# A change to a kernel

A Trainium2 kernel in raw Bass. Each change is traced through the code before it is run; then its result is given, and at the end why.

## The inputs

From the reference program:

~~~python
D_MODEL = 1024
BATCH = 1
SEQ = 256
DEPTH = 2
CTX_LEN = 256
GRID_W = 64
HEAD_DIM = 64
MIX_W = D_MODEL
A_HEADS = D_MODEL // (4 * HEAD_DIM)
A_DK = HEAD_DIM // 2
A_DV = HEAD_DIM
A_W = A_HEADS * HEAD_DIM
B_HEADS = 3 * D_MODEL // (8 * HEAD_DIM)
B_KV_HEADS = 2
B_W = B_HEADS * HEAD_DIM
B_KV_W = B_KV_HEADS * HEAD_DIM
C_HEADS = 3 * D_MODEL // (8 * HEAD_DIM)
C_W = C_HEADS * HEAD_DIM
WIN_H = 8
WIN_W = 16
Q_BLOCK = 128
ROPE_THETA = 10000.0
EPS = 1e-6
SPLIT_SIZES = (A_W, A_W, A_W, A_W, B_W, B_KV_W, B_KV_W, B_W, C_W, C_W, C_W, C_W)
IN_W = sum(SPLIT_SIZES)
N_MIXERS = 2
RMS_EPS = 1e-6
LN_EPS = 1e-5
GMLP_EXPAND = 2
GMLP_WIDTH = GMLP_EXPAND * D_MODEL
GMLP_CHUNK = 128
GMLP_GROUPS = 8
GMLP_GROUP_WIDTH = GMLP_WIDTH // GMLP_GROUPS
HEADS_PER_GROUP = D_MODEL // HEAD_DIM
DILATED_GROUPS = ((128, 1), (512, 4), (2048, 16))
N_DIL_GROUPS = len(DILATED_GROUPS)
ATTN_WIDTH = HEADS_PER_GROUP * HEAD_DIM
ATTN_BLOCK = 128
N_A_LAYERS = (DEPTH + 1) // 2
def setup_inputs(seed=0):
    out = dict(first_inputs(seed))
    for name, value in second_inputs(seed + 1).items():
        if name != "x":
            out[name + "_2"] = value
    return out
def setup_inputs(seed=0):
    import zlib
    import numpy as np
    out = dict(_drawn_inputs(seed))
    spreads = {}
    factors = {'norm_g': 4.282,
     'b_ada': 4.317,
     'diff_q_norm': 8.0,
     'diff_k_norm': 8.0,
     'lambda_q1': 5.256,
     'lambda_k1': 7.892,
     'lambda_q2': 8.0,
     'lambda_k2': 8.0,
     'diff_subln': 6.096,
     'gqa_q_norm': 8.0,
     'gqa_k_norm': 8.0,
     'nat_q_norm': 8.0,
     'nat_k_norm': 8.0,
     'nat_rpb': 8.0,
     'a_ln_b_2': 30.265,
     'norm_post_2': 4.885,
     'a_ln_g_2': 8.0,
     'a_b_s_2': 4.253}
    for name, (base, spread) in spreads.items():
        noise = np.random.default_rng([zlib.crc32(name.encode()), seed]).standard_normal(out[name].shape)
        drawn = base * np.exp(spread * noise) if base else spread * noise
        out[name] = jnp.asarray(drawn.astype(out[name].dtype))
    for name, factor in factors.items():
        out[name] = (out[name] * factor).astype(out[name].dtype)
    return out
~~~

## The kernel

This version passes the check below. Parts that the changes do not touch are left out, as marked.

~~~python
import math
from contextlib import ExitStack
import numpy as np
import concourse.bass as bass
from concourse import mybir
F32 = mybir.dt.float32
F32R = mybir.dt.float32r
ALU = mybir.AluOpType
ACT = mybir.ActivationFunctionType
AX = mybir.AxisListType.X
P = 128
D = 1024
SEQ = 256
KT = D // P
NC = 512
HD = 64
A_HEADS, B_HEADS, B_KV, C_HEADS = 4, 6, 2, 6
EPS = 1e-6
LN_EPS = 1e-5
NEG = -1e30
GRID_W, WIN_H, WIN_W = 64, 8, 16
RPB_W = 2 * WIN_W - 1
BIAS_W = GRID_W + 2 * WIN_W
# ... lines 24 to 26 left out
RPB_LINES = 7
# ... lines 28 to 33 left out
X_TILES, CTX_TILES = (0, 1), (2, 3)
ALL_TILES = X_TILES + CTX_TILES
IN1_CTX = {0: (256, 256), 1: (0, 256), 2: (256, 256), 3: (0, 256), 4: (256, 256), 5: (0, 512), 6: (0, 256)}
PROJ = {
    "in0": (7, 8), "out0": (2, 8), "in1": (7, 8), "out1": (2, 8),
    "gin": (12, 8), "gout": (2, 16), "din": (20, 8), "dout": (2, 8),
}
DIN_COLS = [2 * i for i in range(9)] + [18, 19] + [2 * i + 1 for i in range(9)]
GIN_COLS = [4, 5, 6, 7, 0, 1, 2, 3, 8, 9, 10, 11]
FOLLOWING = {"out0": "in1", "out1": "gin", "gout": "din", "dout": None}
BIAS_ROWS_AT = [(1, 1), (1, 2), (1, 3), (2, 0), (2, 1), (2, 2), (3, 0), (3, 1)]
# ... lines 45 to 51 stand in the diff
    return IN1_CTX[c] if ph == "in1" and tt in CTX_TILES else (0, NC)
def pieces_of(ph):
    return [(ph, c, pair) for c in range(PROJ[ph][0]) for pair in range(PROJ[ph][1] // 2)]
# ... lines 55 to 77 left out
CHUNK_HEADS = {
# ... lines 79 to 84 left out
CHUNK_VALUES = {1: (0, 256, 0), 3: (0, 128, 256), 5: (256, 256, 384), 6: (0, 128, 640)}
CHUNK_GATES = {1: (256, 256, 0), 3: (128, 384, 256), 6: (128, 384, 640)}
V_W = 768
GAIN_AT = {"A": (0, 32), "B": (64, 128), "C": (192, 256)}
SUBLN_AT = 320
def kept_columns(ph, c, tt, col, n):
    lo, w = columns_of(ph, c, tt)
    if ph == "in1" and tt in CTX_TILES:
        need = {0: (256, 512), 1: (0, 256), 2: (384, 512), 3: (0, 128), 4: (384, 512), 5: (0, 512), 6: (0, 128)}[c]
        lo, hi = need
    else:
        hi = lo + w
    a, b = max(lo, col), min(hi, col + n)
    return (a, b - a) if b > a else None
# ... lines 99 to 123 left out
    if ph in FIRST_SCORES:
# ... lines 125 to 135 left out
    tts = ALL_TILES if layer == 0 else X_TILES
    for i, tt in enumerate(tts):
# ... lines 138 to 153 left out
    def at(self, key):
        assert key not in self.found, (self.name, key)
        self.value += self.step
        self.found[key] = self.value
        return self.sem, self.step
    def seen(self, key):
        if self.known is None:
            return self.sem, self.step
        return self.sem, self.known[self.name][key]
def first_then_second_block(nc, a, out, known):
    counts = {}
    with ExitStack() as ctx:
        def sb(name, shape, dt=F32):
            return ctx.enter_context(nc.sbuf_tensor(name, shape, dt))
# ... lines 168 to 175 left out
        h_hi = sb("h_hi", [P, 4096], F32R)
        h_lo = sb("h_lo", [P, 4096], F32R)
        work = sb("work", [P, WORK_W])
        stage = sb("stage", [P, STAGE_W])
        ident = sb("ident", [P, P])
        gains = sb("gains", [P, 2, 384])
        base_tab = sb("base_tab", [P, 2, 3, 48])
        tabs = sb("tabs", [P, 2 * 2 * 2 * 96])
        win_mask = sb("win_mask", [P, GRID_W])
        cols = sb("cols", [P, ROWS])
        cvec = sb("cvec", [P, KT, 2])
# ... lines 187 to 193 stand in the diff
            names = " ".join("abcd"[:len(shape)])
            return v.rearrange(f"p ({names}) -> p {names}", **{k: s for k, s in zip("abcd", shape)}) if len(shape) > 1 else v
# ... lines 196 to 219 left out
        def st(at, n):
            return stage[:, at:at + n]
        heads = [st(512 * i, 512) for i in range(4)]
        swapped = [st(2048, 512), st(2560, 512)]
        sq = st(2560, 512)
        probs = [st(3072 + 512 * i, 512) for i in range(4)]
        pT = [st(5120 + 512 * i, 512) for i in range(2)]
        probs2 = [st(3072, 768), st(3840, 768), gains[:, :, :].rearrange("p l c -> p (l c)")]
        pT2 = [st(4608 + 768 * i, 768) for i in range(2)]
        xn = [st(1024 * i, 1024) for i in range(2)]
        vt = [st(2048 + 1024 * i, 1024) for i in range(2)]
        first_xn = [st(1024 * i, 1024) for i in range(4)]
        junk = st(4096, 512)
        silu_z = [st(2048 + 512 * i, 512) for i in range(4)]
        out_part = [st(5120, 512), st(5632, 512)]
        rows = stage[0:ROWS, 4608:4608 + P]
        lam = st(4832, 256).rearrange("p (f l d) -> p f l d", f=4, l=2)
# ... lines 237 to 242 stand in the diff
            return sm(HEAD_SS + 16 * s, n)
        def rs_of(s, n):
            return sm(HEAD_RS + 16 * s, n)
        def tab(tt, q, which, at, d):
            at += ((tt * 2 + q) * 2 + which) * 96
            return tabs[:, at:at + d]
        landed = [sem(f"landed{i}", 16) for i in range(RAW)]
        start_loads = {n: sem(f"loaded_{n}", 16) for n in (
            "rows", "x", "ctx", "tab", "mask", "gains", "lambdas", "rpb", "gate_bias", "bias", "ln", "ws",
# ... lines 252 to 254 left out
        setup_v, setup_p, setup_a, setup_t = sem("setup_v"), sem("setup_p"), sem("setup_a"), sem("setup_t")
# ... lines 256 to 265 left out
        head_sq, head_sum, head_rstd = sem("head_sq"), sem("head_sum"), sem("head_rstd")
        head_scaled, rope_a, rope_b = sem("head_scaled"), sem("rope_a"), sem("rope_b")
        heads_made, heads_turned = sem("heads_made"), sem("heads_turned")
        values_kept = sem("values_kept")
        tabs_made = sem("tabs_made")
# ... lines 271 to 275 left out
        bias_masked = sem("bias_masked")
        stats, ln_v, ln_p, spatial, gated = sem("stats"), sem("ln_v"), sem("ln_p"), sem("spatial"), sem("gated")
# ... lines 278 to 284 stand in the diff
            return ada_vector.seen((*p, 1, ada_whos(*p[:2])[-1]))
        bank_for, last_in_bank = {}, {}
# ... lines 287 to 292 left out
        def bank_of(*use):
            return banks[bank_for[use]]
        def freed(use):
# ... lines 296 to 298 left out
            if kind == "norm":
                _, ph, tt, half = use
# ... lines 301 to 357 left out
        def head_span(ph, c, tt):
            if ph in ("in0", "in1") and c in CHUNK_HEADS:
                parts = [kept_columns(ph, c, tt, s[0], s[1]) for s in CHUNK_HEADS[c]]
                parts = [q for q in parts if q]
                return parts[0][0], sum(q[1] for q in parts)
            if ph == "din" and DIN_COLS[c] < 18 and (DIN_COLS[c] // 2) % 3 < 2:
                return 0, NC
            return None
# ... lines 366 to 370 left out
        for layer in range(2):
# ... lines 372 to 482 left out
        def _(pe):
# ... lines 484 to 556 left out
            def product(ph, c, p, k, tt):
# ... lines 558 to 567 left out
                lo, w = columns_of(ph, c, tt)
# ... lines 569 to 581 left out
            def head_turn(ph, c, tt):
                span = head_span(ph, c, tt)
                if span is None:
                    return
                pe.wait_ge(*made_heads((ph, c, tt)))
                bank = take(pe, TURN_BANK, "heads", ph, c, tt)
                t = heads[turn_slot(ph, c, tt)]
                for i in range(span[0] // P, (span[0] + span[1]) // P):
                    mm = pe.transpose(bank[:, i * P:(i + 1) * P], t[:, i * P:(i + 1) * P], ident[:, :])
                mm.then_inc(*tpose.at(("heads", ph, c, tt)))
            def project(ph, between=None, after_piece=None, chunk0=0):
                tts = tiles_of(ph)
                pairs = PROJ[ph][1] // 2
                for c in range(chunk0, PROJ[ph][0]):
# ... lines 596 to 613 left out
                    for n, p in enumerate(pieces):
                        if p in ending:
                            continue
                        weights(p)
                        if len(tts) == 4 and n in (0, pairs - 1):
# ... lines 619 to 626 stand in the diff
                            ada_total(*ADA_READY[p])
                        if after_piece:
                            after_piece((p, 1))
# ... lines 630 to 640 left out
                        between(c)
            def by_half(ph, c, p, n, after_piece):
                tts = tiles_of(ph)
# ... lines 644 to 652 stand in the diff
                for tt, p in work:
                    if tt == 0:
                        weights(p)
                    for k in range(2):
                        product(f"out{layer}", 0, p, k, tt)
            def attention1(layer):
# ... lines 659 to 663 left out
                def score(u, i):
                    _, qt, kind, h = u
                    k0 = 0 if qt in X_TILES else 256
                    c = {"A": 0, "B": 2, "C": 5}[kind]
                    if h == 0 and qt == 0:
                        for cc in ([4, 5] if kind == "C" else [c]):
                            for tt in ALL_TILES:
                                pe.wait_ge(*heads_turned.seen((ph, cc, tt)))
                    for m in range(2 if kind == "A" else 1):
# ... lines 673 to 676 left out
                        if kind == "A":
                            col = (2 * h + m) * 32
# ... lines 679 to 686 left out
                def turn(i):
                    u = units[i]
                    pe.wait_ge(*(weighed.seen(u) if u[2] == "A" else exps.seen((layer, prob_at[(u, 0)]))))
# ... lines 690 to 694 left out
                def attend(i):
                    u = units[i]
                    _, qt, kind, h = u
# ... lines 698 to 703 left out
                    vcol, _ = value_columns(kind, h)
# ... lines 705 to 879 left out
        def _(act):
# ... lines 881 to 894 left out
            def norm_tile(ph, tt):
                bias = ph in ("in0", "in1")
# ... lines 897 to 902 left out
                for i in range(4):
                    kt = 4 + i
                    who = 0 if tt in X_TILES else 1
                    ins = act.activation(v[:, kt * P:(kt + 1) * P], bank_of("norm", ph, tt, 1)[:, i * P:(i + 1) * P],
                                         ACT.Identity, scale=norm_scale(ph, kt, who),
                                         bias=ada_cols[:, kt, who:who + 1] if bias else 0.0)
# ... lines 909 to 935 left out
            def process_in(ph, c, beside, turned):
                for tt in tiles_of(ph):
# ... lines 938 to 944 left out
                    if c in CHUNK_VALUES:
                        col, n, place = CHUNK_VALUES[c]
                        steps.append((vals[:, tt, place:place + n], bank[:, col:col + n], ACT.Copy))
                    if c in CHUNK_GATES:
                        col, n, place = CHUNK_GATES[c]
                        if kept_columns(ph, c, tt, col, n):
                            steps.append((gate[:, tt, place:place + n], bank[:, col:col + n], ACT.Silu))
                    if span:
                        before = step_before(u, 4)
                        if before:
                            act.wait_ge(*tpose.seen(("heads", *before)))
# ... lines 956 to 967 left out
            def square_heads(ph, c, k):
                if ph == "din" or c < 0 or k >= len(tiles_of(ph)):
# ... lines 970 to 972 left out
                if span:
                    before = step_before(u, 1)
                    if before:
                        act.wait_ge(*head_sum.seen(before))
                    act.wait_ge(*values_kept.seen(u))
                    a_, b_ = span[0], span[0] + span[1]
                    act.activation(sq[:, a_:b_], heads[u[2]][:, a_:b_], ACT.Square).then_inc(*head_sq.at(u))
            def turned_heads(ph, c, tt):
                span = head_span(ph, c, tt)
                if not span:
                    return
                act.wait_ge(*tpose.seen(("heads", ph, c, tt)))
                t0, n = span[0] // P, span[1] // P
                if ph == "din":
                    col = DIN_COLS[c]
                    tile0 = (col // 6) * 16 + ((col // 2) % 3) * 8 + (col % 2) * 4
                    dst = dqkT
# ... lines 990 to 995 stand in the diff
            def project(ph, process, after_piece=None, turns=None):
                pairs = PROJ[ph][1] // 2
                tts = tiles_of(ph)
                limit = SPLIT_AT[(ph, 0, 0)] + PROJ[ph][0] * pairs if ph == "in0" else len(SPLITS)
                for c in range(PROJ[ph][0] - (1 if FOLLOWING.get(ph) and pairs <= SPLIT else 0)):
                    for n in range(pairs):
# ... lines 1002 to 1009 stand in the diff
                            square_heads(ph, c - 1, n + 2)
                        if turns:
# ... lines 1012 to 1019 stand in the diff
                                process(ph, c)
# ... lines 1021 to 1027 stand in the diff
                            after_piece((p, 1))
            def attention1(layer):
                units = units_of(layer)
                fill = fill_of(layer)
                n_use = [0]
                def expo(u):
                    _, qt, kind, h = u
                    k0 = 0 if qt in X_TILES else 256
                    for m in range(2 if kind == "A" else 1):
# ... lines 1037 to 1045 left out
                        if kind == "C" and qt in X_TILES:
                            act.activation(probs[slot][:, 0:256], probs[slot][:, 0:256], ACT.Exp, scale=-1.0,
                                           bias=nm_col(u, m), accum_out=zc[0])
# ... lines 1049 to 1053 left out
                def keep_turned(i):
# ... lines 1055 to 1059 left out
                    act.activation(pT[i % 2][:, k0:512], bank_of("pT", u)[:, k0:512], ACT.Copy).then_inc(*pT_a.at(u))
# ... lines 1061 to 1104 left out
            def first_scale(tt, half):
# ... lines 1106 to 1110 left out
                for i in range(4):
                    kt = 4 * half + i
                    ins = act.activation(first_vt[half][1][:, i * P:(i + 1) * P], bank_of("norm", "in0", tt, half)[:, i * P:(i + 1) * P],
# ... lines 1114 to 1202 left out
            def dil_exp(i):
                n = DIL * P * (dil_unit(i)[0] + 1)
                act.wait_ge(*row_max.seen(("dil", i)))
                act.activation(probs2[i % 3][:, 0:n], probs2[i % 3][:, 0:n], ACT.Exp, scale=-1.0,
                               bias=sm(DNM + i % 4), accum_out=sm(DZ + i % 4)).then_inc(*exps.at(("dil", i)))
            def dil_keep(i):
                qt = dil_unit(i)[0]
                for part in range(qt + 1):
# ... lines 1211 to 1213 left out
                    lo, n = (512, 256) if part else (0, 512 if qt else 384)
# ... lines 1215 to 1230 left out
        def _(pool):
# ... lines 1232 to 1238 left out
            def power(out_ap, in_ap, n, scale, eps, done, key):
                pool.tensor_scalar(out_ap, in_ap, scale, eps, ALU.mult, ALU.add).then_inc(*means.at((done.name, key)))
                pool.wait_ge(*means.seen((done.name, key)))
                pool.tensor_tensor(out_ap, out_ap, half.broadcast_to([P, n]), ALU.pow).then_inc(*done.at(key))
# ... lines 1243 to 1250 left out
            pool.dma_start(base_tab[:, :, :, :], a["rope_1"].rearrange("(t p) a d -> p t a d", p=P)).then_inc(*start_loads["tab"].at(0))
            pool.dma_start(win_mask[:, :], a["window"]).then_inc(*start_loads["mask"].at(0))
            for layer in range(2):
                for name, col, n in (("diff_q_norm", 0, 32), ("diff_k_norm", 32, 32), ("gqa_q_norm", 64, 64),
                                     ("gqa_k_norm", 128, 64), ("nat_q_norm", 192, 64), ("nat_k_norm", 256, 64),
                                     ("diff_subln", SUBLN_AT, 64)):
                    pool.dma_start(gains[:, layer, col:col + n], a[name][layer:layer + 1, :].broadcast_to([P, n])) \
                        .then_inc(*start_loads["gains"].at((layer, name)))
# ... lines 1259 to 1262 left out
            def bias_rows(k):
# ... lines 1264 to 1274 left out
                pool.tensor_copy(to, rpb_lines.unsqueeze(1).broadcast_to([BIAS_LINES, SKEW_ROWS, RPB_W])).then_inc(*setup_p.at(("skewed", k)))
# ... lines 1276 to 1278 left out
            def load_bias(layer):
                for i in range(2):
                    pool.wait_ge(*bias_out[i].seen(GRID_W // SKEW_ROWS - 2 + i))
                for b in range(2):
                    for h in range(C_HEADS):
                        line = (layer * C_HEADS + h) * RPB_LINES + 1 - b
                        src = a["bias"][line:line + 6, :, WIN_W:WIN_W + GRID_W].rearrange("m q k -> q m k")
                        pool.dma_start(nat_bias[b * GRID_W:(b + 1) * GRID_W, h, :, :], src) \
                            .then_inc(*start_loads["bias"].at((layer, b, h)))
            def mask_bias(layer):
                pool.wait_ge(*start_loads["bias"].seen((layer, 1, C_HEADS - 1)))
                pool.wait_ge(*start_loads["mask"].seen(0))
                for h in range(C_HEADS):
                    ins = pool.tensor_tensor(nat_bias[:, h, :, :], nat_bias[:, h, :, :],
                                             win_mask[:, :].unsqueeze(1).broadcast_to([P, 6, GRID_W]), ALU.add)
                ins.then_inc(*bias_masked.at(layer))
            def make_tabs(layer):
                pool.wait_ge(*start_loads["tab"].seen(0))
                pool.wait_ge(*setup_v.seen("q_gains"))
                for tt in range(2):
                    for q in range(2):
                        for at, d, g in ((0, 32, 0), (32, 64, 64)):
                            g = gains[:, layer, g + q * d:g + (q + 1) * d]
                            o1, o2 = tab(tt, q, 0, at, d), tab(tt, q, 1, at, d)
                            h = d // 2
                            cos, sin, minus_sin = (base_tab[:, tt, i, at // 2:at // 2 + h] for i in range(3))
                            pool.tensor_tensor(o1.rearrange("p (a h) -> p a h", a=2), g.rearrange("p (a h) -> p a h", a=2),
                                               cos.unsqueeze(1).broadcast_to([P, 2, h]), ALU.mult)
                            pool.tensor_tensor(o2[:, 0:h], minus_sin, g[:, h:d], ALU.mult)
                            ins = pool.tensor_tensor(o2[:, h:d], sin, g[:, 0:h], ALU.mult)
                ins.then_inc(*tabs_made.at(layer))
            def process_in(ph, c, stages):
                tts = tiles_of(ph)
# ... lines 1312 to 1318 stand in the diff
                            pool.wait_ge(*heads_made.seen((ph, c, 0)))
                        for col, w, d, name, q in CHUNK_HEADS[c]:
# ... lines 1321 to 1332 stand in the diff
                        process_in(ph, c - 1, (n + 2,))
                        if n == 3:
                            process_in(ph, c, (0, 1))
                        if ph == "in0" and (c, n) in BIAS_ROWS_AT:
                            bias_rows(BIAS_ROWS_AT.index((c, n)))
                        if (ph, c, n) == ("in0", 3, 3):
                            load_bias(0)
            def diff_norm(layer):
                for qt in (ALL_TILES if layer == 0 else X_TILES):
                    pool.wait_ge(*y_made.seen((layer, qt, "A", A_HEADS - 1)))
                    pool.wait_ge(*diff_sum.seen((layer, qt, A_HEADS - 1)))
                    power(sm(DIFF_RS + 4 * qt, 4), sm(DIFF_SS + 4 * qt, 4), 4, 1.0 / HD, EPS, diff_rstd, (layer, qt))
                    y = gate[:, qt, 0:256].rearrange("p (h d) -> p h d", d=HD)
                    sub = gains[:, layer, SUBLN_AT:SUBLN_AT + HD].unsqueeze(1).broadcast_to([P, A_HEADS, HD])
                    pool.tensor_tensor(y, y, sub, ALU.mult).then_inc(*diff_normed.at((layer, qt, "gain")))
                    pool.wait_ge(*diff_normed.seen((layer, qt, "gain")))
                    pool.wait_ge(*diff_rstd.seen((layer, qt)))
                    pool.tensor_tensor(y, y, sm(DIFF_RS + 4 * qt, 4).unsqueeze(2).broadcast_to([P, A_HEADS, HD]), ALU.mult) \
                        .then_inc(*diff_normed.at((layer, qt)))
            make_tabs(0)
# ... lines 1353 to 1359 stand in the diff
            mask_bias(1)
            norm("in1")
# ... lines 1362 to 1366 left out
            pool.dma_start(ln_gb[:, 0, :], a["a_ln_g_2"].broadcast_to([P, GMLP])).then_inc(*start_loads["ln"].at(0))
            pool.dma_start(ln_gb[:, 1, :], a["a_ln_b_2"].broadcast_to([P, GMLP])).then_inc(*start_loads["ln"].at(1))
            pool.dma_start(post_gain, a["norm_post_2"][0:1, :].broadcast_to([P, D])).then_inc(*start_loads["post"].at(0))
# ... lines 1370 to 1375 left out
            for tt in X_TILES:
# ... lines 1377 to 1379 left out
                pool.tensor_tensor(gv[:, tt, :], gv[:, tt, :], ln_gb[:, 1, :], ALU.add).then_inc(*ln_p.at(tt))
# ... lines 1381 to 1392 left out
            pool.dma_start(post_gain, a["norm_post_2"][1:2, :].broadcast_to([P, D])).then_inc(*start_loads["post"].at(1))
            for c in range(20):
                for tt in X_TILES:
                    u = ("din", c, tt)
                    if head_span(*u):
                        pool.wait_ge(*dil_rope.seen(u))
                        t = heads[turn_slot(*u)]
                        pool.tensor_tensor(t, t, swapped[tt], ALU.add).then_inc(*dil_heads_made.at(u))
            post("dout")
        @block.vector
        def _(dve):
# ... lines 1404 to 1451 left out
            def norm_tile(ph, tt):
                bias = ph in ("in0", "in1")
# ... lines 1454 to 1458 left out
                for i in range(4):
                    src, dst = bank_of("norm", ph, tt, 0)[:, i * P:(i + 1) * P], v[:, i * P:(i + 1) * P]
                    if bias:
                        ins = dve.tensor_scalar(dst, src, norm_scale(ph, i, who), ada_cols[:, i, who:who + 1], ALU.mult, ALU.add)
                    else:
                        ins = dve.tensor_scalar(dst, src, norm_scale(ph, i, who), None, ALU.mult)
                ins.then_inc(*scaled_v.at((ph, tt)))
# ... lines 1466 to 1497 left out
            def project(ph, process, after_piece=None):
                pairs = PROJ[ph][1] // 2
                limit = SPLIT_AT[(ph, 0, 0)] + PROJ[ph][0] * pairs if ph == "in0" else len(SPLITS)
                for c in range(PROJ[ph][0] - (1 if FOLLOWING.get(ph) and pairs <= SPLIT else 0)):
                    for n in range(pairs):
                        p = (ph, c, n)
                        if ph in FOLLOWING and c == PROJ[ph][0] - 1 and n >= pairs - SPLIT:
# ... lines 1505 to 1507 left out
                        first_block = ph in ("in0", "in1")
                        if first_block:
                            process(ph, c - 1, (n + 2,), ("sum",) if n < pairs - 1 else ("sum", "finish"))
                        if p in ADA_READY:
# ... lines 1512 to 1521 stand in the diff
                            split_until(min(limit, SPLIT_AT[p] + SPLIT + (1 if ph in FOLLOWING else 0)))
                            process(ph, c)
                            split_until(min(limit, SPLIT_AT[p] + SPLIT + 1))
            def process_in(ph, c, stages=(0, 1), parts=("sum", "finish")):
                if c not in CHUNK_HEADS:
                    return
                layer = int(ph[2])
                d = CHUNK_HEADS[c][0][2]
                def sum_squares(tt):
                    u = (ph, c, tt)
                    lo, w = head_span(*u)
                    dve.wait_ge(*head_sq.seen(u))
                    dve.tensor_reduce(ss_of(tt % 2, w // d), sq[:, lo:lo + w].rearrange("p (n d) -> p n d", d=d), AX, ALU.add) \
                        .then_inc(*head_sum.at(u))
                def scale(tt):
                    u = (ph, c, tt)
                    lo, w = head_span(*u)
                    t = heads[tt][:, lo:lo + w].rearrange("p (n d) -> p n d", d=d)
                    dve.wait_ge(*head_rstd.seen(u))
                    dve.tensor_tensor(t, t, rs_of(tt % 2, w // d).unsqueeze(2).broadcast_to([P, w // d, d]), ALU.mult) \
                        .then_inc(*head_scaled.at(u))
# ... lines 1543 to 1566 stand in the diff
                    if k < len(tts) and "sum" in parts:
                        sum_squares(tts[k])
                    if 1 <= k <= len(tts) and "finish" in parts:
                        scale(tts[k - 1])
                    if k >= 2 and "finish" in parts:
                        finish(tts[k - 2])
            def out_tile(ph, c, tt):
# ... lines 1574 to 1576 left out
                dve.tensor_tensor(out_part[tt % 2], bank_of("proj", *u)[:, :], ada_gate[:, who, c * NC:(c + 1) * NC], ALU.mult) \
# ... lines 1578 to 1584 left out
            def attention1(layer):
                units = units_of(layer)
                fill = fill_of(layer)
                def unit_max(u):
                    _, qt, kind, h = u
                    k0 = 0 if qt in X_TILES else 256
                    for m in range(2 if kind == "A" else 1):
# ... lines 1592 to 1594 left out
                        if kind == "C" and qt in X_TILES:
# ... lines 1596 to 1601 left out
                            dve.tensor_tensor_reduce(probs[n % 4][:, 0:256], bank[:, 0:256], near, -1.0, sm(NM1 + n % 4),
                                                     ALU.add, ALU.min, nm_col(u, m)).then_inc(*row_max.at((u, m)))
                        else:
                            dve.tensor_reduce(nm_col(u, m), bank[:, k0:512], AX, ALU.max, negate=True).then_inc(*row_max.at((u, m)))
                def weigh(u):
                    _, qt, kind, h = u
# ... lines 1608 to 1610 left out
                    if kind == "A":
# ... lines 1612 to 1616 left out
                        dve.tensor_scalar(sm(NM1 + 4), sm(RZ + n % 8 + 1), sm(NLAM + layer), z0, ALU.mult, ALU.mult).then_inc(*recips.at(u))
                        dve.wait_ge(*recips.seen(u))
                        p0, p1 = probs[n % 4][:, k0:512], probs[(n + 1) % 4][:, k0:512]
                        dve.scalar_tensor_tensor(p0, p1, sm(NM1 + 4), p0, ALU.mult, ALU.add).then_inc(*weighed.at(u))
                    elif kind == "C" and qt in X_TILES:
                        dve.wait_ge(*exps.seen((layer, n)))
                        dve.tensor_tensor(z_col(u, 0)[0], z_col(u, 0)[0], z_col(u, 0)[1], ALU.add).then_inc(*weighed.at(u))
# ... lines 1624 to 1628 left out
                def output(u):
                    _, qt, kind, h = u
# ... lines 1631 to 1634 left out
                    col = {"A": 0, "B": 256, "C": 640}[kind] + h * HD
# ... lines 1636 to 1663 left out
            def ada_keep_row(j):
# ... lines 1665 to 1668 left out
                dve.tensor_copy(ada_rows[at % 2], bank_of("ada_row", j)[:, :]).then_inc(*ada_row_made.at(j))
            dve.memset(cpad[:, :, :], 0.0).then_inc(*setup_v.at("cpad_zero"))
            dve.wait_ge(*setup_p.seen("ident"))
            dve.tensor_reduce(pick[:, :], ident[:, :].rearrange("p (g w) -> p w g", w=32)[:, 0:2, :], AX, ALU.add).then_inc(*setup_v.at("pick"))
            dve.wait_ge(*setup_t.seen("rows"))
            dve.tensor_copy(cols[:, :], bank_of("rows")[:, 0:ROWS]).then_inc(*setup_v.at("cols"))
            dve.wait_ge(*setup_v.seen("cpad_zero"))
            dve.wait_ge(*setup_a.seen("cvec"))
            dve.tensor_copy(cpad[:, :, 0:2], cvec[:, :, :]).then_inc(*setup_v.at("cpad"))
            def first_scale(tt, half):
# ... lines 1679 to 1681 left out
                for i in range(4):
                    kt = 4 * half + i
                    ins = dve.tensor_scalar(first_vt[half][0][:, i * P:(i + 1) * P], bank_of("norm", "in0", tt, half)[:, i * P:(i + 1) * P],
                                            norm_scale("in0", kt, who), ada_cols[:, kt, who:who + 1], ALU.mult, ALU.add)
                ins.then_inc(*scaled_v.at(("in0", tt, half)))
            def first_h_lo(tt, half):
                dve.wait_ge(*h_hi_made.seen(("in0", tt, half)))
# ... lines 1689 to 1694 stand in the diff
                normalise("in0", tt)
            ada_keep_row(2)
            normalise("in0", 3)
            ada_keep("ada0", 2)
            for half in range(2):
# ... lines 1700 to 1702 left out
                split_until(2 * half + 2)
                first_h_lo(1, half)
                first_scale(2, half)
# ... lines 1706 to 1711 stand in the diff
                    ada_keep_row(3)
                    ada_keep("ada0", 3)
            split_until(6)
            dve.wait_ge(*start_loads["lambdas"].seen((3, 1)))
            for layer in range(2):
                for i in range(2):
# ... lines 1718 to 1730 stand in the diff
                e1, e2 = sm(LAM_EXP + 2 * layer), sm(LAM_EXP + 2 * layer + 1)
                dve.tensor_tensor(sm(NLAM + layer), e2, e1, ALU.subtract).then_inc(*setup_v.at(("lam", layer)))
                dve.wait_ge(*setup_v.seen(("lam", layer)))
                dve.tensor_scalar(sm(NLAM + layer), sm(NLAM + layer), -lam_init, None, ALU.add).then_inc(*setup_v.at(("nlam", layer)))
# ... lines 1735 to 1742 left out
            def process_gin(ph, c):
# ... lines 1744 to 1751 left out
                if 6 <= c <= 9:
                    j = c - 6
                    for tt in X_TILES:
                        dve.wait_ge(*spatial.seen((j, tt)))
                        for i in range(2):
# ... lines 1757 to 1759 left out
                            ins = dve.scalar_tensor_tensor(u, bank[:, i * 256:(i + 1) * 256], cols[:, 48 + g:49 + g], u, ALU.add, ALU.mult)
                        ins.then_inc(*gated.at((j, tt)))
                if c >= 8:
                    for tt in X_TILES:
                        dve.wait_ge(*values_kept.seen((ph, c, tt)))
                        u = gu[:, tt, (c - 8) * NC:(c - 7) * NC]
                        dve.tensor_tensor(u, u, silu_z[((c - 8) * 2 + tt) % 4], ALU.mult).then_inc(*gated.at(("z", c - 8, tt)))
            def layer_norm(place):
# ... lines 1768 to 1778 left out
                else:
                    dve.wait_ge(*start_loads["ln"].seen(1))
                    dve.wait_ge(*ln_v.seen((tt, "scaled")))
                    dve.tensor_tensor(gv[:, tt, :], gv[:, tt, :], ln_gb[:, 0, :], ALU.mult).then_inc(*ln_v.at((tt, "gain")))
# ... lines 1783 to 1865 left out
    row, col = (t // GRID_W).astype(np.float32), (t % GRID_W).astype(np.float32)
# ... lines 1867 to 1895 left out
        a["bias"] = nc.dram_tensor("bias", (2 * C_HEADS * RPB_LINES, GRID_W, BIAS_W), F32).ap()
        out = nc.dram_tensor("out_0_dram", (1, SEQ, D), F32, kind="ExternalOutput").ap()
        return nc, first_then_second_block(nc, a, out, known)
    _, known = build(None)
    nc, _ = build(known)
    r = _run(nc, [arrays], core_ids=[0])
    return r.results[0]["out_0_dram"]
~~~

## The check

Each version is built for the chip and then run in the instruction-level simulator with its race detector on. The run must end, and the outputs must be finite and agree with the reference within bounds. A version can fail by a data race, a semaphore race, a deadlock, NaN or inf, wrong values, a read of memory that it has not written, or a refusal by the build. The simulator fills memory that was never written with NaN and refuses most reads of bytes that still belong to an earlier tile.

## Change 1, to the kernel above

~~~diff
--- before.py
+++ after.py
@@ -45,7 +45,15 @@
 BIAS_ROWS_AFTER = {1: ("in0", 0, 3), 2: ("in0", 0, 3), 3: ("in0", 1, 0), 4: ("in0", 1, 2), 5: ("in0", 2, 0), 6: ("in0", 2, 2), 7: ("in0", 2, 3)}
 GATED_TURNS = {("gin", 10, 1): 0, ("gin", 11, 1): 1, ("gout", 0, 0): 2, ("gout", 0, 1): 3}
 HALF_TURNED = {19: 0, 20: 1}
+FIRST_TURNED = {(1, 2, 1): 0, (1, 3, 0): 1, (1, 3, 1): 2, (2, 0, 0): 3}
 TURNED_AFTER = {(2, 0): 0, (2, 1): 1, (3, 0): 2, (3, 1): 3}
+def turned_at(ph, c, n, k):
+    if ph == "din" or c > 2:
+        return (c - 1, TURNED_AFTER[(n, k)]) if c and (n, k) in TURNED_AFTER else None
+    tt = FIRST_TURNED.get((c, n, k))
+    return None if tt is None else (0, tt)
+def roped(c, tt):
+    return c in (0, 2) and tt in X_TILES
 def tiles_of(ph):
     return ALL_TILES if ph in ("in0", "out0", "in1") else X_TILES
 def columns_of(ph, c, tt):
@@ -187,7 +195,7 @@
         ones = sb("ones", [P, P])
         ada_cols = sb("ada_cols", [P, 16, 2])
         a_scale = sb("a_scale", [P, KT, 2])
-        small = sb("small", [P, 240])
+        small = sb("small", [P, 252])
         def region(at, shape):
             n = int(np.prod(shape))
             v = work[:, at:at + n]
@@ -237,6 +245,9 @@
         SS, RS, NM, Z, RZ, NM1 = 0, 8, 12, 16, 224, 24
         DIFF_SS, DIFF_RS, LN_MV, LN_RS, POST_SS, POST_SUM, POST_RS = 32, 48, 64, 68, 70, 74, 76
         DNM, DZ, DRZ, HEAD_SS, HEAD_RS, LAM_SUM, LAM_EXP, NLAM, POWER, STATS = 80, 84, 88, 96, 128, 160, 164, 168, 170, 172
+        GAIN_COLS = 240
+        def gain_col(layer, name, q):
+            return GAIN_COLS + 6 * layer + 2 * "ABC".index(name) + q
         def sm(col, n=1):
             return small[:, col:col + n]
         def ss_of(s, n):
@@ -278,7 +289,9 @@
         post_sum, post_v = sem("post_sum"), sem("post_v")
         dil_rope, dil_heads_made = sem("dil_rope"), sem("dil_heads_made")
         def made_heads(u):
-            return (dil_heads_made if u[0] == "din" else heads_made).seen(u)
+            if u[0] == "din":
+                return dil_heads_made.seen(u)
+            return (heads_made if roped(*u[1:]) else head_scaled).seen(u)
         def ada_whos(name, j):
             return (0,) if name == "ada1" and j >= 4 else (0, 1)
         def ada_used(p):
@@ -619,8 +632,8 @@
                             for tt in tts:
                                 for k in range(2):
                                     product(ph, c, p, k, tt)
-                                if tt % 2 and c and (n, tt // 2) in TURNED_AFTER:
-                                    head_turn(ph, c - 1, TURNED_AFTER[(n, tt // 2)])
+                                if tt % 2 and turned_at(ph, c, n, tt // 2):
+                                    head_turn(ph, *turned_at(ph, c, n, tt // 2))
                         else:
                             by_half(ph, c, p, n, after_piece)
                         if p in ADA_READY:
@@ -644,9 +657,9 @@
                 for k in range(2):
                     for tt in tts:
                         product(ph, c, p, k, tt)
-                    tt = TURNED_AFTER.get((n, k))
-                    if c and tt in tts:
-                        head_turn(ph, c - 1, tt)
+                    at = turned_at(ph, c, n, k)
+                    if at and at[1] in tts:
+                        head_turn(ph, *at)
                     if k == 0 and after_piece:
                         after_piece((p, 0))
             def output_products(layer, work):
@@ -990,6 +1003,18 @@
                 else:
                     tile0 = CHUNK_TILE0[c]
                     dst = qkT
+                if ph != "din" and not roped(c, tt):
+                    if (ph, c, tt) == ("in0", 0, X_TILES[-1] + 1):
+                        act.wait_ge(*setup_v.seen("gain_cols"))
+                    for col, w, _, name, q in CHUNK_HEADS[c]:
+                        kept = kept_columns(ph, c, tt, col, w)
+                        if kept:
+                            t0, n = kept[0] // P, kept[1] // P
+                            ins = act.activation(dst[:, tile0 + t0:tile0 + t0 + n, tt * P:(tt + 1) * P],
+                                                 bank_of("heads", ph, c, tt)[:, t0 * P:(t0 + n) * P].rearrange("p (k t) -> p k t", k=n),
+                                                 ACT.Identity, scale=sm(gain_col(int(ph[2]), name, q)), bias=0.0)
+                    ins.then_inc(*heads_turned.at((ph, c, tt)))
+                    return
                 act.activation(dst[:, tile0 + t0:tile0 + t0 + n, tt * P:(tt + 1) * P],
                                bank_of("heads", ph, c, tt)[:, t0 * P:(t0 + n) * P].rearrange("p (k t) -> p k t", k=n),
                                ACT.Copy).then_inc(*heads_turned.at((ph, c, tt)))
@@ -1002,8 +1027,9 @@
                         p = (ph, c, n)
                         if ph in FOLLOWING and c == PROJ[ph][0] - 1 and n >= pairs - SPLIT:
                             continue
-                        if c and TURNED_AFTER.get((n, 0)) in tts:
-                            turned_heads(ph, c - 1, TURNED_AFTER[(n, 0)])
+                        at = [turned_at(ph, c, n, k) for k in range(2)]
+                        if at[0] and at[0][1] in tts:
+                            turned_heads(ph, *at[0])
                         if after_piece:
                             after_piece((p, 0))
                         if ph in ("in0", "in1"):
@@ -1012,8 +1038,8 @@
                             turns(p)
                         if n < pairs - 1:
                             split_until(min(limit, SPLIT_AT[p] + SPLIT + 1))
-                        if c and n < pairs - 1 and TURNED_AFTER.get((n, 1)) in tts:
-                            turned_heads(ph, c - 1, TURNED_AFTER[(n, 1)])
+                        if n < pairs - 1 and at[1] and at[1][1] in tts:
+                            turned_heads(ph, *at[1])
                         if n < pairs - 1 or not after_piece:
                             if n == pairs - 1:
                                 split_until(min(limit, SPLIT_AT[p] + SPLIT + (1 if ph in FOLLOWING else 0)))
@@ -1021,7 +1047,7 @@
                                 split_until(min(limit, SPLIT_AT[p] + SPLIT + 1))
                         else:
                             process(ph, c, lambda: after_piece((p, 1)),
-                                    lambda: turned_heads(ph, c - 1, TURNED_AFTER[(n, 1)]) if c else None)
+                                    lambda: turned_heads(ph, *at[1]) if at[1] and at[1][1] in tts else None)
                             split_until(min(limit, SPLIT_AT[p] + SPLIT + 1))
                             continue
                         if after_piece:
@@ -1312,7 +1338,13 @@
                 if c not in CHUNK_HEADS:
                     return
                 for k in stages:
-                    if 1 <= k <= len(tts) and c in (0, 2) and tts[k - 1] in X_TILES:
+                    if k < len(tts):
+                        u = (ph, c, tts[k])
+                        d = CHUNK_HEADS[c][0][2]
+                        n = head_span(*u)[1] // d
+                        pool.wait_ge(*head_sum.seen(u))
+                        power(rs_of(tts[k] % 2, n), ss_of(tts[k] % 2, n), n, 1.0 / d, EPS, head_rstd, u)
+                    if 1 <= k <= len(tts) and roped(c, tts[k - 1]):
                         tt = tts[k - 1]
                         pool.wait_ge(*head_scaled.seen((ph, c, tt)))
                         if tt == 1:
@@ -1321,12 +1353,6 @@
                             ins = rope_product(pool, swapped[0][:, col:col + w], stage, 512 * tt + col, STAGE_W, w, d,
                                                tab(tt, q, 1, 0 if name == "A" else 32, d))
                         ins.then_inc(*rope_b.at((ph, c, tt)))
-                    if k < len(tts):
-                        u = (ph, c, tts[k])
-                        d = CHUNK_HEADS[c][0][2]
-                        n = head_span(*u)[1] // d
-                        pool.wait_ge(*head_sum.seen(u))
-                        power(rs_of(tts[k] % 2, n), ss_of(tts[k] % 2, n), n, 1.0 / d, EPS, head_rstd, u)
             def project_in(ph):
                 for c in range(7):
                     for n in range(4):
@@ -1353,7 +1379,7 @@
             project_in("in0")
             mask_bias(0)
             diff_norm(0)
-            pool.wait_ge(*heads_made.seen(("in0", 5, 3)))
+            pool.wait_ge(*heads_made.seen(("in0", 2, X_TILES[-1])))
             make_tabs(1)
             pool.wait_ge(*y_made.seen(units_of(0)[-1]))
             load_bias(1)
@@ -1512,10 +1538,12 @@
                             ada_keep(*ADA_READY[p])
                         if after_piece:
                             after_piece((p, 1))
-                        if first_block and n < pairs - 1:
+                        if first_block and c != 1 and n < pairs - 1:
                             process(ph, c - 1, (n + 2,), ("finish",))
                         if n < pairs - 1:
                             split_until(min(limit, SPLIT_AT[p] + SPLIT + 1))
+                        if first_block and c == 1 and n < pairs - 1:
+                            process(ph, c - 1, (n + 2,), ("finish",))
                         if p in ADA_BESIDE:
                             ada_products(ADA_BESIDE[p])
                         if n == pairs - 1:
@@ -1543,24 +1571,22 @@
                 def finish(tt):
                     u = (ph, c, tt)
                     lo, w = head_span(*u)
-                    rope = c in (0, 2) and tt in X_TILES
+                    if not roped(c, tt):
+                        return
                     dve.wait_ge(*head_scaled.seen(u))
-                    if rope:
-                        dve.wait_ge(*tabs_made.seen(layer))
-                        dve.wait_ge(*rope_b.seen(u))
+                    dve.wait_ge(*tabs_made.seen(layer))
+                    dve.wait_ge(*rope_b.seen(u))
                     for col, w_, _, name, q in CHUNK_HEADS[c]:
                         k = kept_columns(ph, c, tt, col, w_)
                         if not k:
                             continue
                         t = heads[tt][:, k[0]:k[0] + k[1]].rearrange("p (n d) -> p n d", d=d)
-                        g = tab(tt, q, 0, 0 if name == "A" else 32, d) if rope else \
-                            gains[:, layer, GAIN_AT[name][q]:GAIN_AT[name][q] + d]
+                        g = tab(tt, q, 0, 0 if name == "A" else 32, d)
                         ins = dve.tensor_tensor(t, t, g.unsqueeze(1).broadcast_to([P, k[1] // d, d]), ALU.mult)
-                    if rope:
-                        ins.then_inc(*rope_a.at(u))
-                        dve.wait_ge(*rope_a.seen(u))
-                        t = heads[tt][:, lo:lo + w]
-                        ins = dve.tensor_tensor(t, t, swapped[0][:, lo:lo + w], ALU.add)
+                    ins.then_inc(*rope_a.at(u))
+                    dve.wait_ge(*rope_a.seen(u))
+                    t = heads[tt][:, lo:lo + w]
+                    ins = dve.tensor_tensor(t, t, swapped[0][:, lo:lo + w], ALU.add)
                     ins.then_inc(*heads_made.at(u))
                 tts = tiles_of(ph)
                 for k in stages:
@@ -1689,6 +1715,27 @@
                 hi = hT4(h_hi, "in0", half * 4, tt).bitcast(F32)
                 dve.tensor_tensor(hT4(h_lo, "in0", half * 4, tt), first_vt[half][tt % 2].rearrange("p (k t) -> p k t", k=4),
                                   hi, ALU.subtract).then_inc(*h_lo_made.at(("in0", tt, half)))
+            def scale_gains():
+                dve.wait_ge(*start_loads["gains"].seen((1, "diff_subln")))
+                for layer in range(2):
+                    lam_init = 0.8 - 0.6 * math.exp(-0.3 * layer)
+                    for col, n, f in ((0, 32, 32 ** -0.5), (64, 64, HD ** -0.5), (192, 64, HD ** -0.5), (SUBLN_AT, 64, 1 - lam_init)):
+                        g = gains[:, layer, col:col + n]
+                        ins = dve.tensor_scalar(g, g, f, None, ALU.mult)
+                ins.then_inc(*setup_v.at("q_gains"))
+            def gains_down():
+                dve.wait_ge(*setup_v.seen("q_gains"))
+                dve.wait_ge(*setup_v.seen("lambda_sums"))
+                for layer in range(2):
+                    for name, d in (("A", 32), ("B", HD), ("C", HD)):
+                        for q in range(2):
+                            n = 6 * layer + 2 * "ABC".index(name) + q
+                            at = GAIN_AT[name][q]
+                            ins = dve.tensor_tensor_reduce(st(4096 + P * n if n < 4 else 4608 + P * n, P).rearrange("p (n d) -> p n d", d=d),
+                                                           ident[:, :].rearrange("p (n d) -> p n d", d=d),
+                                                           gains[:, layer, at:at + d].unsqueeze(1).broadcast_to([P, P // d, d]),
+                                                           1.0, 0.0, ALU.mult, ALU.add, sm(gain_col(layer, name, q)))
+                ins.then_inc(*setup_v.at("gain_cols"))
             ada_keep_row(0)
             ada_keep("ada0", 0)
             for tt in (0, 1, 2):
@@ -1706,6 +1753,8 @@
                 first_h_lo(2, half)
                 if half == 0:
                     ada_keep_row(1)
+                else:
+                    scale_gains()
                 first_h_lo(3, half)
                 if half == 0:
                     ada_keep("ada0", 1)
@@ -1718,13 +1767,7 @@
                     ins = dve.tensor_tensor_reduce(st(5120 + 32 * (2 * layer + i), 32), lam[:, 2 * i, layer, :], lam[:, 2 * i + 1, layer, :],
                                                    1.0, 0.0, ALU.mult, ALU.add, sm(LAM_SUM + 2 * layer + i))
             ins.then_inc(*setup_v.at("lambda_sums"))
-            dve.wait_ge(*start_loads["gains"].seen((1, "diff_subln")))
-            for layer in range(2):
-                lam_init = 0.8 - 0.6 * math.exp(-0.3 * layer)
-                for col, n, f in ((0, 32, 32 ** -0.5), (64, 64, HD ** -0.5), (192, 64, HD ** -0.5), (SUBLN_AT, 64, 1 - lam_init)):
-                    g = gains[:, layer, col:col + n]
-                    ins = dve.tensor_scalar(g, g, f, None, ALU.mult)
-            ins.then_inc(*setup_v.at("q_gains"))
+            gains_down()
             dve.wait_ge(*setup_a.seen("lambda_exp"))
             for layer in range(2):
                 lam_init = 0.8 - 0.6 * math.exp(-0.3 * layer)
~~~

### Trace

1. Hunks in order.
 - `FIRST_TURNED`, `turned_at` and `roped` retime the turns of chunk 0 and name the rotated cases.
 - `small` grows from 240 to 252 columns, and `gain_col` maps into 240..251.
 - `made_heads` gives `head_scaled` when the head is not roped.
 - PE takes its turn places from `turned_at` in both branches.
 - ACT `turned_heads` gains a scaled copy from the TURN bank into `qkT`, and ACT `project` follows `turned_at`.
 - Pool puts `power` before the rope product, and its wait before `make_tabs(1)` becomes `("in0", 2, 1)`.
 - DVE moves "finish" after the split when c = 1, and `finish` returns at once when not roped.
 - `scale_gains` moves earlier. `gains_down` is new and writes stage scratch and 12 columns of `small`.

2. Turn schedule, PE, in0.
 - Chunk 1: n=2 is the by-half branch. k=0 gives None and k=1 gives (0,0).
 - n=3: tt=1 gives (1,3,0) → (0,1), and tt=3 gives (1,3,1) → (0,2).
 - Chunk 2: n=0, tt=1 gives (2,0,0) → (0,3). The other keys with c=2 give None, and the turn they drop was chunk 1, which has no span.
 - c=3 onward returns `(c - 1, TURNED_AFTER[...])` as before, so chunk 2 is turned under c=3. Every (0,tt) is turned once, in tt order.
 - gin and out phases may get a tuple, but `head_span` is None there and both engines return.

3. ACT schedule.
 - (1,2): `at[1]` = (0,0), after the split.
 - (1,3): `at[0]` = (0,1) at the start, and `at[1]` = (0,2) through the lambda.
 - (2,0): `at[0]` = (0,3). This is PE's order, so the `tpose` and `heads_turned` counts match it.
 - Where `process_in` calls `turned` is left out. It was already called for every c, and PE's turn still follows tt=3's products, the place it had before.

4. Does the later finish deadlock? DVE:
 - end of c=0: sum 0, sum 1, scale 0.
 - c=1, n=0: sum 2, split, scale 1, finish 0.
 - n=1: sum 3, split, scale 2, finish 1.
 - n=2: split, scale 3.

 PE needs `heads_made(0,0)` only after (1,2)'s products, `heads_made(0,1)` inside (1,3), `head_scaled(0,2)` at the end of (1,3), and `head_scaled(0,3)` in (2,0). Each comes after a DVE split issued at least one piece earlier. ACT's split at n=2 precedes its wait on `tpose` (0,0), so DVE's split at n=2 does not hang on that wait. The body of `split_until` is left out; the printed order shows no cycle.

5. Pool order.
 - Stage 1: power 1 waits `head_sum` 1, which DVE issues before scale 0. Then rope 0 waits `head_scaled` 0.
 - Stage 2: power 2 waits `head_sum` 2, issued before scale 1. Then rope 1 waits `head_scaled` 1 and `heads_made(0,0)`. Finish 0 needs `head_scaled` 0, `tabs_made` 0 and `rope_b` 0, all already given. DVE scale 2 needs `head_rstd` 2, which now comes before rope 1. No ring.
 - Does power 2 overwrite `rs_of(0)` while scale 0 reads it? `head_sum` 2 is incremented by an instruction after scale 0 on DVE, whose queue is strict FIFO. The Trainium skill (VectorE) says the drain keeps the next op from starting until the pipe empties. Its warning concerns a same-engine read of fresh data, and here only a finished read is needed. Across chunks, power (2,0) against scale (0,2) has the same form.
 - `ss_of` slot 0 is rewritten by sum 2, after scale 0 waited for `head_rstd` 0, which follows power's read.

6. Removed waits in `finish`: `head_scaled`, and the `heads_made` increment when not roped.
 - PE's `made_heads` now waits `head_scaled` for those, whose increment sits on the last writer of `heads[tt]`. Slot reuse by ACT waits `tpose.seen(("heads", *before))`.
 - Beside PE's wait through `made_heads`, the printed waits on `heads_made`: `(ph, c, 0)` under a roped tt=1, and `("in0", 2, 1)`. Both keys exist. Other waits may be in omitted lines, which cannot be checked.
 - `make_tabs(1)` overwrites `tabs`. The last reader on DVE is the finish of (in0,2,1), whose later add increments the awaited `heads_made`, and `rope_a` was waited between. This closes.

7. Are the gain values right?
 - `gains_down` computes sum over j of ident[p,j]·gain[j mod d] = gain[p mod d]. After the transpose, partition p holds column 128·t + p, and 128 is a multiple of 32 and of 64, so the factor fits.
 - Kept spans such as (384,128) or (256,256) start on multiples of 128, and `tile0 + t0` places tiles as the old single copy did. in1 ctx in chunk 2 keeps only k: t0=3, n=1, `ins` set.
 - q picks the `gain_col` column in both writer and reader, and the writer fills it from `GAIN_AT[name][q]`. Layer is `int(ph[2])`. The query factors are included through the `q_gains` wait.

8. Scratch of `gains_down`: n=0..3 lies at 4096..4607, and n=4..11 at 5120..6143.
 - Does it meet live data? `first_xn` ends at 4096. `rows` (4608..4735) and `lam` (4832..5087) are skipped. Lambda scratch 5120..5247 is covered by the `lambda_sums` wait. `out_part` already reaches 6144, so it is in bounds.
 - `junk` (4096..4607): the code that writes it is left out, so that ordering cannot be quoted; DVE has issued all four `normalise` calls by then. `probs` and `pT` are written by attention, whose exponentials wait `row_max` from later DVE instructions.
 - `first_vt`, `rpb_lines` and the skew buffers are defined in omitted lines, so overlap there is not decidable.

9. Who orders `gain_cols` before ACT? `(ph, c, tt) == ("in0", 0, 2)` is the first non-roped turn in ACT's order (step 3) and waits `gain_cols`, incremented on the last reduction. Later turns follow on the same queue. DVE reaches `gains_down` before `project`, so no hang.

10. `scale_gains` at half=1 runs once. It waits for the last of 14 gain DMAs on one semaphore, so the full count is required. `make_tabs` still waits `q_gains`. `setup_v` values follow DVE issue order, found by `at`.

11. Legality: the scaled copy reads PSUM, writes SBUF `qkT` and takes a `[P,1]` scale, as `norm_tile` does with Identity; the reduction reads two SBUF inputs in the same quadrant. `small` adds 48 bytes per partition.

12. Nothing printed fails. The riskiest access is the `small` gain column read by ACT, closed by `act.wait_ge(*setup_v.seen("gain_cols"))`. Next is the stage scratch against unseen views. The forecast is that the version will pass.

Verdict before the run: it passes the check (chance of passing: 82 in 100).

### Result

The version passed the check. It also gave the right result on a Trainium2 chip.

## Why change 1 passed

A near version failed with a data race:

~~~text
RaceCondition: Single-core race (core 0)
WRITE(stage) without proper synchronization with prior op WRITE(stage) which is DVE instruction #57, but this WRITE is only synchronized with DVE instructions through #53.
Prior Instruction I-10826 : DVE TENSOR_TENSOR_REDUCE wait:S[loaded_lambdas]>=128 out=[dt.float32@stage_set+5120:[[6144, 128], [1, 32]], dt.float32@small_set+160:[[252, 128], [1, 1]]] in=[dt.float32@stage_set+4832:[[6144, 128], [1, 32]], dt.float32@stage_set+4896:[[6144, 128], [1, 32]], 0, 1] isa_opcode=174 verify=True op_name=TENSOR_TENSOR_REDUCE rd1_en=True subdim=0 shape=CustomDveShape.TTSS imm2=0.0 row=1 perf_max=0 stateful=False 
[cut]
~~~

From that version to this one:

~~~diff
--- before.py
+++ after.py
@@ -1726,4 +1726,5 @@
             def gains_down():
                 dve.wait_ge(*setup_v.seen("q_gains"))
+                dve.wait_ge(*setup_v.seen("lambda_sums"))
                 for layer in range(2):
                     for name, d in (("A", 32), ("B", HD), ("C", HD)):
~~~

`gains_down` writes reduction scratch in `stage`. For n = 4, `4608 + P * n` is 5120, so it covers 5120..5247. The four lambda reductions write `5120 + 32 * (2 * layer + i)`, 32 wide, which is the same 128 columns. Both run on DVE, and the place holds through `dve.wait_ge(*setup_v.seen("lambda_sums"))`.

The `q_gains` wait cannot stand in for it. `scale_gains` now runs earlier, inside the half = 1 pass, so its `setup_v` value stands before the one that the lambda reductions give, and a wait on it says nothing of them.

The near version lacks only the `lambda_sums` line. Its message names I-10826, writing `stage_set+5120` and `small_set+160` (`LAM_SUM`), as DVE instruction #57, while the later `stage` write is synchronized only through #53. The message is cut before the second instruction. The only line that differs is a DVE wait at the head of `gains_down`, and the reduction there that covers column 5120 is the one for n = 4.

The deciding rule comes from the message and the repair together: two DVE writes to the same bytes need a semaphore wait or an explicit drain between them, and the race detector does not count queue order. `lambda_sums` is incremented by the last lambda reduction. The full version passed in the simulator and gave the right result on the chip; the near version on a chip is not run.

The trace in hindsight. Step 8 decided it: it placed n = 4..11 at 5120..6143 and closed 5120..5247 with the `lambda_sums` wait. The recount agrees, the last block being 6016..6143.

Step 5 gives only half of the drain rule; the VectorE page adds that a next op that is not held starts earlier. The order there rests on `head_sum` of a later DVE reduction. Step 12 put the ACT gain read first and the scratch second; the near run failed in the scratch.

Steps 3, 4, 6 and 8 rested partly on left-out lines: where `turned` is called, `split_until`, other `heads_made` waits, and the writers of `junk` and other `stage` views. The result settles those doubts for the checked run.

To carry over. When a change adds scratch in a shared buffer, compute its column range against every neighbouring scratch user on the same engine, and check that a wait reaches the last earlier writer. A wait on an earlier value of the same semaphore does not cover it.
